# One transformer layer: modulated norms, attention, routed experts, final norm

A Trainium2 kernel in raw Bass, and a series of changes to it. Each change is traced through the code, then its result is given.

The kernel gives each engine its own instruction stream and orders the streams only by semaphore counts. The sync engine streams weight chunks through a ring of eight SBUF slots, and `PS` is one PSUM tensor of eight banks shared by all phases. Attention, the output projection and the router come first, with the modulation rows summed on the vector engine alongside. The 32 experts then run in groups of four: `gate_up` fills bank 0 or 1, `hid_transpose` bank 3, `down` banks 4 and 5, and `scatter` banks 6 and 7. `result` scales each expert's product into `yd`, `acc_add` adds the scattered rows to `acc`, and a last norm scales `acc`.

## The inputs

The reference program's inputs, by name, type and shape:

~~~text
x: float32 [1, 256, 2048]
c: float32 [1, 2048]
rel_bias: float32 [32, 32]
w_ada: float32 [1, 2048, 12288]
b_ada: float32 [1, 12288]
norm1_g: float32 [1, 2048]
norm2_g: float32 [1, 2048]
w_qkv: float32 [1, 2048, 4352]
attn_sinks: float32 [1, 16]
swa_out_g: float32 [1, 1024]
moba_out_g: float32 [1, 1024]
w_o: float32 [1, 2048, 2048]
w_group: float32 [1, 2048, 4]
b_group: float32 [1, 4]
w_expert_router: float32 [1, 2048, 32]
b_expert_router: float32 [1, 32]
w_gate: float32 [1, 32, 2048, 512]
w_up: float32 [1, 32, 2048, 512]
w_down: float32 [1, 32, 512, 2048]
final_g: float32 [2048]
~~~

## The kernel

This version passes the check below. Parts that the changes do not touch are left out, as marked.

~~~python
import math
from contextlib import ExitStack
import numpy as np
import concourse.bass as bass
from concourse import mybir
F32 = mybir.dt.float32
I32 = mybir.dt.int32
ALU = mybir.AluOpType
ACT = mybir.ActivationFunctionType
AX = mybir.AxisListType
P = 128
D = 2048
T = 256
H = T // P
KT = D // P
HD = 64
NHA, NHB = 16, 16
NH = NHA + NHB
KVA = 2
WINDOW = 128
BUCKETS = 32
MAX_DIST = 2048
G, EPG = 4, 8
E = G * EPG
FE = 512
NR = G + E
SLOTS = 64
EPS = 1e-6
NEG = -1e30
HIGH = 3.0e38
SCALE = 1.0 / math.sqrt(HD)
RING = 8
SLOT = 4096
CW = 256
QT = 4
QC = QT * P
COLS = [0, (NHA + 2 * KVA) * HD, (NHA + 2 * KVA + NHB) * HD, (NHA + 2 * KVA + 2 * NHB) * HD]
QKV_CHUNKS = QT * len(COLS) + 1
PE0 = 16
HALF = D // 2
SH1, SC1, G1, SH2, SC2, G2 = range(6)
UL = 384
EXP_CHUNKS = 6
def rel_bucket(dist):
    n = np.maximum(dist, 0)
    exact = BUCKETS // 2
    nf = np.maximum(n, 1).astype(np.float32)
    large = exact + (np.log(nf / np.float32(exact)) / np.float32(math.log(MAX_DIST / exact))
                     * np.float32(BUCKETS - exact)).astype(np.int32)
    return np.where(n < exact, n, np.minimum(large, BUCKETS - 1))
GROUP = ([(0, k) for k in range(4)] + [(1, k) for k in range(4)] + [(0, 4), (0, 5)] + [(2, k) for k in range(4)]
         + [(1, 4), (1, 5)] + [(3, k) for k in range(4)] + [(2, 4), (2, 5), (3, 4), (3, 5)])
GU_AT = [GROUP.index((i, 0)) for i in range(4)]
DN_AT = [GROUP.index((i, 4)) for i in range(4)]
GU_END = [k + 4 for k in GU_AT]
DN_END = [k + 2 for k in DN_AT]
C_ID, C_TRI, C_ONE = 0, P, 2 * P
C_IOTA = 3 * P
C_DG = C_IOTA + SLOTS
C_DE = C_DG + G
C_REV = C_DE + EPG
C_N = C_REV + P
PAIRS = 2 * T
ROUNDS = T // SLOTS
# ... lines 65 to 82 left out
HALVES = [(G1, 0), (G1, 1), (SC2, 0), (SC2, 1), (SH2, 0), (SH2, 1), (G2, 1), (G2, 0)]
LAST = QT + len(HALVES) - 1
IN_LOW = {QT, QT + 1, QT + 3, QT + 5, QT + 7}
BUFFER_BEFORE = {1: 0, 2: 1, 3: 2, QT + 1: QT, QT + 2: 3, QT + 3: QT + 1, QT + 4: QT + 2, QT + 5: QT + 3,
                 QT + 6: QT + 4, QT + 7: QT + 5}
def half_part(j):
    return QT + j
ROWS = ([(0, t) for t in range(KT)]
# ... lines 91 to 95 left out
ROW_NO = {row: n + 1 for n, row in enumerate(ROWS)}
SUMS = [0, 1, 2, half_part(0), 3, half_part(1), half_part(2), half_part(3), half_part(4), half_part(5)]
SUM_NO = {u: n + 1 for n, u in enumerate(SUMS)}
def stream_plan():
    order = []
    def add(kind, i, who, value):
        order.append((kind, i, len(order) % RING, who, value))
    def rows(u, *ks):
        for k in ks:
            add("rows", (u, k), "rows", ROW_NO[u, 4 * k + 3])
    def qkv(q, k):
        add("qkv", (q, k), "qkv", 4 * (4 * q + k + 1) if q < QT else 4 * 4 * QT + 1)
    def wo(g, half):
        if (g, half) == (0, 0):
            add("wo", (g, half), "pe", PE0)
        else:
            add("wo", (g, half), "wo", 4 * g + (2 * half + 2 if g else 4))
# ... lines 113 to 151 left out
def layer_kernel(nc, x, c, rel_bias, w_ada, b_ada, norm1_g, norm2_g, w_qkv, attn_sinks, swa_out_g,
# ... lines 153 to 164 left out
    u_scr = nc.dram_tensor("u_scr", [NH, UL], F32, kind="Internal").ap()
    m_scr = nc.dram_tensor("m_scr", [2 * KT, P], F32, kind="Internal").ap()
    with ExitStack() as ctx:
        def sb(name, n, dt=F32):
            return ctx.enter_context(nc.sbuf_tensor(name, [P, n], dt))
        def sem(name):
            return ctx.enter_context(nc.semaphore(name))
# ... lines 172 to 175 left out
        W = sb("W", 7424)
# ... lines 177 to 184 left out
        PS = ctx.enter_context(nc.psum_tensor("PS", [P, 8, 512], F32))
        def slot(s):
            return ring[:, s * SLOT:(s + 1) * SLOT]
# ... lines 188 to 196 left out
        VW = (KVA + NHB) * HD
# ... lines 198 to 201 left out
        L = W[:, o:o + 4 * 384].rearrange("p (b t) -> p b t", b=4)
        PT = W[:, o + 4 * 384:o + 8 * 384].rearrange("p (b t) -> p b t", b=4)
        Ls = [L[:, i] for i in range(4)]
        NL = len(Ls)
# ... lines 206 to 220 left out
        EQ = W[:, 2048:2560].rearrange("p (h n) -> p h n", h=H)
# ... lines 222 to 238 left out
        def small(n):
            at[0] += n
            assert at[0] <= 665
            return sm[:, at[0] - n:at[0]]
# ... lines 243 to 256 left out
        def rt(*dims):
            n = int(np.prod(dims))
            v = W[:, rt_at[0]:rt_at[0] + n]
            rt_at[0] += n
            names = "abc"[:len(dims)]
            if len(dims) == 1:
                return v
            spec = "p (" + " ".join(names) + ") -> p " + " ".join(names)
            return v.rearrange(spec, **dict(zip(names, dims)))
# ... lines 266 to 270 left out
        FG = (S0 + EXP_CHUNKS * E - RING) % RING
# ... lines 272 to 308 left out
        def on_ring(eng, kind, i):
            s, _, value = number[kind, i]
            eng.wait_ge(landed[s], value)
            return slot(s)
        def chain(eng, s):
            n = [0]
            def link(ins):
                n[0] += 1
                ins.then_inc(s, 1)
                eng.wait_ge(s, n[0])
            return link
        CPB = CW // P
        QB = 4 * QT
        EACH = [[2, 1, 2, 1, 2, 1, 2, 1, 2, 2, 1, 1, 1, 2, 2, 1]] * (QT - 1) + [[1, 2] * 7 + [1, 2]]
        X_AT = [18, 20, 22, 24, 26, 28]
        block = ctx.enter_context(nc.Block())
        def query(k, b):
            b0 = k * NHA // 2 + b * CPB
            return qT[:, b0:b0 + CPB, :].rearrange("p b (h t) -> p (b h) t", h=H)
        def backwards(ps):
            return bass.AP(ps.tensor, ps.offset + P - 1, [list(ps.ap[0]), [P, 2 * CPB], [-1, P]])
        def own_half(b, r):
            return kTb[64 * r:64 * r + 64, 4 * b + r:4 * b + r + 3:2, :]
        def half_rows(ps, r):
            return ps[64 * r:64 * r + 64, :].rearrange("p (b t) -> p b t", b=2)
        def value(b):
            return v_sb[:, b // 2, P + b % 2 * 512:P + b % 2 * 512 + 512]
        @block.sync
        def _(sp):
# ... lines 338 to 348 left out
            def read_by(sp, who, value):
                sp.wait_ge({"pe": pe_chunk, "qkv": qb_ps, "rows": rows_ok, "bias": lg_ok, "x": tx_ps, "wo": wo_ps}[who], value)
            def load(s, turn, dst, src):
                if turn > 1:
                    read_by(sp, *held[s][turn - 2])
                sp.dma_start(dst, src).then_inc(landed[s], 16)
            def expert_chunk(e, k, s):
                if k < 4:
                    v = (gate_v, up_v)[k % 2]
                    t0 = (k // 2) * (KT // 2)
                    return (slot(s).rearrange("p (t n) -> p t n", n=FE), v[e, :, t0:t0 + KT // 2, :])
                return (slot(s).rearrange("p (t n) -> p t n", n=D), down_v[e, :, 2 * (k - 4):2 * (k - 4) + 2, :])
            def expert_load(m):
                if m < RING:
                    read_by(sp, *held[m][-1])
                else:
                    sp.wait_ge(pe_chunk, PE0 + m - RING + 1)
                i, k = GROUP[m % 24]
                dst, src = expert_chunk(4 * (m // 24) + i, k, (S0 + m) % RING)
                sp.dma_start(dst, src).then_inc(landed[(S0 + m) % RING], 16)
# ... lines 369 to 410 left out
            def final_gain():
                sp.dma_start(fgb, bass.AP(final_g.tensor, final_g.offset, [[0, P], [1, D]])).then_inc(fg_in, 16)
            sp.wait_ge(pe_chunk, PE0 + EXP_CHUNKS * E - RING + 1)
            final_gain()
# ... lines 415 to 433 left out
        def _(pool):
            pool.dma_start(line, line_d).then_inc(line_in, 16)
            pool.dma_start(relb, rel_bias).then_inc(line_in, 16)
            pool.dma_start(sink, bass.AP(attn_sinks.tensor, attn_sinks.offset, [[0, P], [1, NHA]])).then_inc(small_in, 16)
            nc.gpsimd.memset(r12[:, KT * PAIRS:KT * PAIRS + SLOTS], 0.0).then_inc(pad_ok, 1)
            nc.gpsimd.memset(kTb, 0.0).then_inc(pad_ok, 1)
# ... lines 440 to 442 left out
            def add_square(b):
                i, n = divmod(b, KT // 2)
                if n:
                    pool.wait_ge(sq_ok, b + 1)
                    total = ysq[:, i * T:(i + 1) * T]
                    nc.gpsimd.tensor_tensor(total, total, sq[:, b % 2 * T:(b % 2 + 1) * T], ALU.add).then_inc(ysq_ok, 1)
                    pool.wait_ge(ysq_ok, b - i)
# ... lines 450 to 453 left out
            pool.wait_ge(y_ps, NH // 2)
            pool.dma_start(wr[:, :, 0:G], w_group[0].rearrange("(t p) n -> p t n", p=P)).then_inc(rw_in, 16)
            pool.dma_start(wr[:, :, G:NR], w_router[0].rearrange("(t p) n -> p t n", p=P)).then_inc(rw_in, 16)
            pool.dma_start(rb[:, 0:G], bass.AP(b_group.tensor, b_group.offset, [[0, P], [1, G]])).then_inc(rw_in, 16)
            pool.dma_start(rb[:, G:NR], bass.AP(b_router.tensor, b_router.offset, [[0, P], [1, E]])).then_inc(rw_in, 16)
            pool.wait_ge(yss_ps, 2)
            pool.dma_start(iota_pairs, cst_d[:, C_N:C_N + PAIRS]).then_inc(pairs_in, 16)
            pool.wait_ge(abT_ok, 1)
            pool.dma_start(m_scr, abT).then_inc(ab_out, 16)
            pool.wait_ge(ab_out, 16)
            flat = m_scr.rearrange("(s t) p -> s (t p)", s=2)
            for i in range(2):
                pool.dma_start(BA2[:, KT * i:KT * (i + 1)], flat[i].rearrange("(p t) -> p t", t=KT)).then_inc(ab2_in, 16)
            def windows(r, g):
                for i in range(4):
                    first = pool.value_load(base_i[0:1, bass.ds(E * r + 4 * g + i, 1)], min_val=0, max_val=PAIRS)
                    free = GU_END[i - 2] if i > 1 else GU_END[i + 2] - 24
                    pool.wait_ge(pe_chunk, PE0 + EXP_CHUNKS * E * r + 24 * g + free)
                    span = bass.AP(hTc.tensor, hTc.offset + first, [list(hTc.ap[0]), [PAIRS, KT], [1, SLOTS]])
                    nc.gpsimd.tensor_copy(hE[i % 2], span).then_inc(win_ok, 1)
# ... lines 474 to 486 left out
        def _(act):
            A = nc.scalar
# ... lines 489 to 495 left out
            act.wait_ge(ms_ok, 1)
            A.activation(rstd, rstd, ACT.Sqrt).then_inc(rt_ok, 1)
            for i in range(0, KT // 2, 2):
                act.wait_ge(tr_ps, i + 1)
                A.activation(hT[:, 2 * i:2 * i + 2, :], PS[:, i % 4, :].rearrange("p (k t) -> p k t", k=2),
                             ACT.Copy).then_inc(tr_act, 1)
            def affine(q):
                act.wait_ge(ab_ok, q + 1)
                if q == 0:
                    act.wait_ge(tr_act, KT // 4)
                    act.wait_ge(tr_dve, KT // 4)
                for t in (QT * q, QT * q + 2):
                    A.activation(hT[:, t, :], hT[:, t, :], ACT.Identity, scale=A1[:, t:t + 1],
                                 bias=B1[:, t:t + 1]).then_inc(aff_act, 1)
            affine(0)
            for k in range(4):
                if k == 3:
                    affine(1)
                for b in range(4):
# ... lines 515 to 517 left out
                    if k < 2:
                        A.activation(query(k, b), backwards(ps), ACT.Copy, scale=-SCALE).then_inc(qkv_ok, 1)
                    elif k == 2:
                        act.wait_ge(pad_ok, 3)
                        A.activation(own_half(b, 0), half_rows(ps, 0), ACT.Copy)
                        A.activation(own_half(b, 1), half_rows(ps, 1), ACT.Copy).then_inc(qkv_ok, 1)
                    else:
                        A.activation(value(b), ps, ACT.Copy).then_inc(qkv_ok, 1)
            affine(2)
            affine(3)
# ... lines 528 to 530 left out
            for g in range(KVA):
                for r in range(2):
                    A.activation(kTa[64 * r:64 * r + 64, 2 * g + r, :], ps[64 * g:64 * g + 64, 0:T], ACT.Copy)
            A.activation(v_sb[:, :, 0:P], ps[:, T:2 * T].rearrange("p (h n) -> p h n", h=H), ACT.Copy).then_inc(qkv_ok, 1)
            def exps(h):
                act.wait_ge(lg_ok, h + 1)
# ... lines 537 to 544 left out
            def pt_evac(h):
                act.wait_ge(pt_ps, h + 1)
                if h >= 4:
                    act.wait_ge(y_ps, (h - 4) // 2 + 1)
                A.activation(PT[:, h % 4, :], PS[:, 2 + h % 2, 0:384], ACT.Copy).then_inc(pt_ok, 1)
            def squares(b):
                act.wait_ge(y_ok, b + 1)
# ... lines 552 to 558 left out
            def x_evac(j):
                act.wait_ge(tx_ps, j + 1)
                A.activation(x1T[:, 2 * j:2 * j + 2, :], PS[:, 7, :].rearrange("p (b t) -> p b t", b=2),
                             ACT.Copy).then_inc(xT_ok, 1)
            act.wait_ge(small_in, 16)
            for h in range(NH + 7):
# ... lines 565 to 572 left out
                if h == NH:
                    A.activation(dmy, dmy, ACT.Sqrt)
                if h == NH + 1:
                    act.wait_ge(yms_ok, 1)
                    A.activation(rowsA, rowsA, ACT.Sqrt).then_inc(yrt_ok, 1)
            for j in range(len(X_AT), KT // 2):
                x_evac(j)
            act.wait_ge(yms_ok, 2)
            A.activation(rowsB, rowsB, ACT.Sqrt).then_inc(yrt_ok, 1)
            for n in range(KT):
                act.wait_ge(x1T_ok, n + 1)
                if n == 0:
                    A.activation(sqsum, x1T[:, n, :], ACT.Square).then_inc(sqx_ok, 1)
                else:
                    if n >= 5:
                        act.wait_ge(sqs_ok, n - 4)
                    A.activation(sqt[:, n % 4, :], x1T[:, n, :], ACT.Square).then_inc(sqx_ok, 1)
            act.wait_ge(ab2_ps, 1)
            A.activation(abT, PS[0:2 * KT, 5, 0:P], ACT.Copy).then_inc(abT_ok, 1)
            act.wait_ge(ms_ok, 2)
            A.activation(rstd, rstd, ACT.Sqrt).then_inc(rt_ok, 1)
            A.activation(dmy, dmy, ACT.Exp)
            act.wait_ge(rl_ps, 1)
            A.activation(lgT, PS[0:NR, 4, 0:T], ACT.Copy).then_inc(rl_ok, 1)
            def tokens_evac(i):
                h, n0 = i // 4, i % 4 * 512
                act.wait_ge(tk_ps, i + 1)
                A.activation(x1[:, h, n0:n0 + 512], PS[:, i % 4, :], ACT.Copy).then_inc(x1_ok, 1)
            for i in range(3):
                tokens_evac(i)
            act.wait_ge(ge_in, 1)
            A.activation(R_ge, R_ge, ACT.Exp).then_inc(ge_ok, 1)
            tokens_evac(3)
            tokens_evac(4)
            act.wait_ge(e2_in, 1)
            A.activation(R_e2, R_e2, ACT.Exp).then_inc(e2_ok, 1)
            tokens_evac(5)
            act.wait_ge(cnt_ps, 1)
            A.activation(cntT, PS[0:E, 6, 0:P], ACT.Copy).then_inc(cnt_ok, 1)
            tokens_evac(6)
            tokens_evac(7)
# ... lines 614 to 619 left out
            for b in range(4):
                A.activation(g2b[:, 512 * b:512 * b + 512], PS[:, 4 + b, :], ACT.Copy).then_inc(fin_ok, 1)
            def selT_evac(p):
                act.wait_ge(st_ps, p + 1)
                A.activation(selT, PS[:, 2, 0:T], ACT.Copy).then_inc(selT_ok, 1)
            def expert_group(q):
                def exp_gate(i):
                    act.wait_ge(pe_chunk, PE0 + 24 * q + GU_END[i])
                    if i:
                        act.wait_ge(hid_ok, 4 * q + i)
                    A.activation(ex, PS[:, i % 2, 0:T], ACT.Exp, scale=-1.0).then_inc(ex_ok, 1)
                def hidT_evac(i):
                    act.wait_ge(hd_ps, 4 * q + i + 1)
                    A.activation(hidT, PS[:, 3, 0:T].rearrange("p (b n) -> p b n", b=2), ACT.Copy).then_inc(hidT_ok, 1)
                exp_gate(0)
                selT_evac(2 * q)
                exp_gate(1)
                hidT_evac(0)
                exp_gate(2)
                hidT_evac(1)
                exp_gate(3)
                hidT_evac(2)
                selT_evac(2 * q + 1)
                hidT_evac(3)
            with act.Fori(0, E // 4) as g:
                expert_group(g)
            act.wait_ge(routed, 1)
            n_over = act.value_load(ovi[0:1, 0:1], min_val=0, max_val=1)
            with act.If(n_over > 0):
                with act.Fori(1, ROUNDS) as r:
                    with act.Fori(0, E // 4) as g:
                        expert_group(E // 4 * r + g)
                act.wait_ge(acc_ok, 4 * E * ROUNDS + 1)
            for h in range(H):
                for ch in range(4):
                    act.wait_ge(acc_ok, 8 * (E // 2 - 1) + 4 * h + ch + 2)
                    A.activation(sqr, acc[:, h, 512 * ch:512 * ch + 512], ACT.Square,
                                 accum_out=part[:, h, ch:ch + 1]).then_inc(f_ms, 1)
                    act.wait_ge(f_ms, 4 * h + ch + 1)
                act.wait_ge(f_rt, h + 1)
                A.activation(rstd[:, h:h + 1], rstd[:, h:h + 1], ACT.Sqrt).then_inc(f_r, 1)
        @block.vector
        def _(dve):
            V = nc.vector
            link = chain(dve, v_ch)
            def mean_sq(dst, src, n):
                link(V.tensor_scalar(dst, src, 1.0 / n, EPS, ALU.mult, ALU.add))
            dve.wait_ge(silu_e, 1)
            link(V.tensor_scalar_add(cE, cE, 1.0))
            link(V.reciprocal(cE, cE))
            V.tensor_tensor(cT, cT, cE, ALU.mult).then_inc(silu_c, 1)
            dve.wait_ge(u_ps, 1)
            V.tensor_tensor(u_sb, PS[0:NH, 7, 0:UL], line[:, UL:2 * UL], ALU.add).then_inc(u_ok, 1)
            row_at = [0]
            def row():
                u, t = ROWS[row_at[0]]
                w = on_ring(dve, "rows", (u, t // 4)).rearrange("p (t n) -> p t n", t=4)[:, t % 4]
                total = acc_of[u in IN_LOW]
                if t == 0:
                    if u in BUFFER_BEFORE:
                        dve.wait_ge(sum_ps, SUM_NO[BUFFER_BEFORE[u]])
                    ins = V.tensor_scalar(total, w, cT[:, 0:1], None, ALU.mult)
                else:
                    dve.wait_ge(rows_ok, ROW_NO[u, t - 1])
                    ins = V.scalar_tensor_tensor(total, w, cT[:, t:t + 1], total, ALU.mult, ALU.add)
                ins.then_inc(rows_ok, 1)
                row_at[0] += 1
            def shift_scale(q):
# ... lines 688 to 697 left out
                for t in (QT * q + 1, QT * q + 3):
                    V.tensor_scalar(hT[:, t, :], hT[:, t, :], A1[:, t:t + 1], B1[:, t:t + 1], ALU.mult,
                                    ALU.add).then_inc(aff_dve, 1)
            def columns(j):
                pt_, half = HALVES[j]
                n = SUM_NO[half_part(j)]
                dst = {G1: g1c, SC2: A2n, SH2: B2n}[pt_][:, 8 * half:8 * half + 8]
                dve.wait_ge(sum_ps, n)
                V.tensor_tensor(dst, PS[:, 5, 384:392], dst, ALU.add).then_inc(sum_ok, 1)
                dve.wait_ge(sum_ok, n)
                if pt_ == SC2:
                    link(V.tensor_tensor(dst, dst, g2n[:, 8 * half:8 * half + 8], ALU.mult))
# ... lines 710 to 731 left out
            for h in range(H):
                V.tensor_scalar(idr[:, h * P:(h + 1) * P], ident, rstd[:, h:h + 1], None, ALU.mult).then_inc(id_ok, 1)
            for _ in range(2):
                row()
# ... lines 736 to 763 left out
            def logits(h):
# ... lines 765 to 767 left out
                B = on_ring(dve, "bias", h // 16).rearrange("p (h k) -> p h k", h=16)[:, h % 16, :]
# ... lines 769 to 774 left out
            def normalise(h):
                dve.wait_ge(p_ok, h + 1)
                Lh = Ls[h % NL]
                if h < NHA:
                    link(V.tensor_tensor(psum_[:, h, :], psum_[:, h, :], esink[:, h, :], ALU.add))
                link(V.reciprocal(rden[:, h, :], psum_[:, h, :]))
                V.tensor_scalar(Lh[:, 0:T], Lh[:, 0:T], rden[:, h, 0:1], None, ALU.mult)
                V.tensor_scalar(Lh[:, T:384], Lh[:, T:384], rden[:, h, 1:2], None, ALU.mult).then_inc(pn_ok, 1)
            def y_evac(b):
                dve.wait_ge(y_ps, b + 1)
                V.tensor_copy(yT[:, b, :], PS[:, 4 + b % 2, 0:T]).then_inc(y_ok, 1)
# ... lines 786 to 795 left out
            def normal_y(b, scale, ok):
                V.scalar_tensor_tensor(yT[:, b, :], yT[:, b, :], goT[:, b:b + 1], scale, ALU.mult, ALU.mult).then_inc(ok, 1)
            dve.wait_ge(yrt_ok, 1)
            link(V.reciprocal(rowsA, rowsA))
            for b in range(KT // 2):
                normal_y(b, rowsA, ynA_ok)
            dve.wait_ge(yss_ps, 2)
            V.tensor_scalar(rowsB, PS[:, 6, T:2 * T], 1.0 / (NHA * HD), EPS, ALU.mult, ALU.add).then_inc(yms_ok, 1)
            dve.wait_ge(yrt_ok, 2)
            link(V.reciprocal(rowsB, rowsB))
            for b in range(KT // 2, KT):
                normal_y(b, rowsB, ynB_ok)
            def residual(g):
                for n in range(4 * g, 4 * g + 4):
                    dve.wait_ge(wo_ps, n + 1)
                    dve.wait_ge(xT_ok, n // 2 + 1)
                    V.scalar_tensor_tensor(x1T[:, n, :], PS[:, n % 4, 0:T], g1c[:, n:n + 1],
                                           x1T[:, n, :], ALU.mult, ALU.add).then_inc(x1T_ok, 1)
                for n in range(max(1, 4 * g), 4 * g + 4):
                    dve.wait_ge(sqx_ok, n + 1)
                    if n > 1:
                        dve.wait_ge(sqs_ok, n - 1)
                    V.tensor_tensor(sqsum, sqsum, sqt[:, n % 4, :], ALU.add).then_inc(sqs_ok, 1)
            for g in range(4):
                if g == 1:
                    dve.wait_ge(ynA_ok, KT // 2)
                    dve.wait_ge(ynB_ok, KT // 2)
                for _ in range(KT):
                    row()
                if g == 2:
                    columns(4)
                if g == 3:
                    columns(5)
                    bw_t = wrB.rearrange("p (e t) -> p t e", t=KT)
                    link(V.tensor_tensor(bw_t, wr, B2n.unsqueeze(2).to_broadcast([P, KT, NR]), ALU.mult))
                    V.reduce_sum(bw, wrB.rearrange("p (e t) -> p e t", t=KT), axis=AX.X).then_inc(bw_ok, 1)
                residual(g)
                if g == 1:
                    columns(3)
                    dve.wait_ge(rw_in, 64)
                    V.tensor_tensor(wrA, wr, A2n.unsqueeze(2).to_broadcast([P, KT, NR]), ALU.mult).then_inc(wrA_ok, 1)
            dve.wait_ge(bw_ps, 1)
            link(V.tensor_tensor(rbs, PS[:, 6, 0:NR], rb, ALU.add))
            dve.wait_ge(ss_ps, 1)
            V.tensor_scalar(rstd, PS[:, 7, 0:H], 1.0 / D, EPS, ALU.mult, ALU.add).then_inc(ms_ok, 1)
            link(V.memset(posx[:, :, E:E + 4], -1.0))
            link(V.memset(gatex[:, :, E:E + 4], 0.0))
            dve.wait_ge(rt_ok, 2)
            link(V.reciprocal(rstd, rstd))
            dve.wait_ge(rt_ps, 1)
            for h in range(H):
                link(V.scalar_tensor_tensor(R_lg[:, h], PS[:, 5, h * NR:(h + 1) * NR], rstd[:, h:h + 1], rbs, ALU.mult, ALU.add))
            def first_largest(dst, val, desc, n, top, tmp):
                link(V.reduce_max(top, val, axis=AX.X))
                link(V.tensor_tensor(tmp, val, top.unsqueeze(2).to_broadcast([P, H, n]), ALU.is_equal))
                link(V.tensor_tensor(tmp, tmp, desc.unsqueeze(1).to_broadcast([P, H, n]), ALU.mult))
                link(V.reduce_max(R_m, tmp, axis=AX.X))
                link(V.tensor_tensor(dst, tmp, R_m.unsqueeze(2).to_broadcast([P, H, n]), ALU.is_equal))
            grp = R_lg[:, :, 0:G]
            first_largest(R_goh, grp, cst[:, C_DG:C_DG + G], G, R_gm, R_t4)
            V.tensor_tensor(R_ge, grp, R_gm.unsqueeze(2).to_broadcast([P, H, G]), ALU.subtract).then_inc(ge_in, 1)
            for h in range(H):
                link(V.tensor_tensor(R_x[:, h], R_lg[:, h, G:NR].rearrange("p (g e) -> p g e", g=G),
                                     R_goh[:, h].unsqueeze(2).to_broadcast([P, G, EPG]), ALU.mult))
                link(V.reduce_sum(R_in[:, h], R_x[:, h].rearrange("p g e -> p e g"), axis=AX.X))
            desc = cst[:, C_DE:C_DE + EPG]
# ... lines 862 to 866 left out
            def by_group(dst, val):
                for h in range(H):
                    ins = V.tensor_tensor(dst[:, h].rearrange("p (g e) -> p g e", g=G),
                                          R_goh[:, h].unsqueeze(2).to_broadcast([P, G, EPG]),
                                          val[:, h].unsqueeze(1).to_broadcast([P, G, EPG]), ALU.mult)
                return ins
# ... lines 873 to 909 left out
            def build_sel(g, n):
                shape = [P, 4, SLOTS]
                for h in range(H):
                    pos4 = posx[:, h, bass.ds(4 * g, 4)].unsqueeze(2).to_broadcast(shape)
                    V.tensor_tensor(EQ[:, h].rearrange("p (e s) -> p e s", e=4), pos4,
                                    iota.unsqueeze(1).to_broadcast(shape), ALU.is_equal).then_inc(eq_ok, 1)
                dve.wait_ge(eq_ok, 2 * n + 2)
                for h in range(H):
                    gt4 = gatex[:, h, bass.ds(4 * g, 4)].unsqueeze(2).to_broadcast(shape)
                    V.tensor_tensor(selg[:, h].rearrange("p (e s) -> p e s", e=4),
                                    EQ[:, h].rearrange("p (e s) -> p e s", e=4), gt4, ALU.mult).then_inc(sel_ok, 1)
            def acc_add(p):
                for k in range(2 * 4):
                    h, ch = k // 4, k % 4
                    dve.wait_ge(sc_ps, 8 * p + k + 1)
                    a = acc[:, h, 512 * ch:512 * ch + 512]
                    V.tensor_tensor(a, a, PS[:, 6 + k % 2, :], ALU.add).then_inc(acc_ok, 1)
            def silu_up(g, i):
                dve.wait_ge(ex_ok, 4 * g + i + 1)
                V.tensor_scalar_add(ex, ex, 1.0).then_inc(silu_st, 1)
                dve.wait_ge(silu_st, 12 * g + 3 * i + 1)
                V.reciprocal(ex, ex).then_inc(silu_st, 1)
                dve.wait_ge(silu_st, 12 * g + 3 * i + 2)
                V.tensor_tensor(ex, ex, PS[:, i % 2, 0:T], ALU.mult).then_inc(silu_st, 1)
                dve.wait_ge(silu_st, 12 * g + 3 * i + 3)
                if i:
                    dve.wait_ge(hd_ps, 4 * g + i)
                V.tensor_tensor(hid, ex, PS[:, i % 2, T:2 * T], ALU.mult).then_inc(hid_ok, 1)
            def result(g, i):
                dve.wait_ge(pe_chunk, PE0 + 24 * g + DN_END[i])
                ydv = yd.rearrange("p (i q n) -> p i q n", i=2, q=2)
                g2v = g2b.rearrange("p (i q n) -> p i q n", i=2, q=2)
                for q in range(2):
                    rows = slice(64 * q, 64 * q + 64)
                    V.tensor_tensor(ydv[64 * (i % 2):64 * (i % 2) + 64, :, q, :], PS[rows, 4:6, :],
                                    g2v[rows, :, q, :], ALU.mult).then_inc(yd_ok, 1)
            build_sel(0, 0)
            for t in range(1, KT, 2):
                row()
                row()
                dve.wait_ge(ga_ps, t + 1)
                if t == 1:
                    dve.wait_ge(ab2_in, 32)
                V.tensor_scalar(hTc[:, t, :], PS[:, t % 4, :], A2[:, t:t + 1], B2[:, t:t + 1], ALU.mult,
                                ALU.add).then_inc(hg_dve, 1)
            assert row_at[0] == len(ROWS)
            dve.wait_ge(fin_ok, 4)
            def expert_group(g, q, n):
                silu_up(q, 0)
                silu_up(q, 1)
                result(q, 0)
                silu_up(q, 2)
                result(q, 1)
                acc_add(2 * q)
                silu_up(q, 3)
                result(q, 2)
                dve.wait_ge(st_ps, 2 * q + 2)
                build_sel(g + 1, n + 1)
                result(q, 3)
                acc_add(2 * q + 1)
# ... lines 970 to 973 left out
                with dve.Fori(1, ROUNDS) as r:
                    V.tensor_scalar(posx, posx, -float(SLOTS), None, ALU.add).then_inc(shift_ok, 1)
                    dve.wait_ge(shift_ok, r)
                    build_sel(0, (E // 4 + 1) * r)
                    with dve.Fori(0, E // 4) as g:
                        expert_group(g, E // 4 * r + g, (E // 4 + 1) * r + g)
                dve.wait_ge(fg_in, 32)
            dve.wait_ge(fg_in, 16)
            for h in range(H):
                dve.wait_ge(f_ms, 4 * h + 4)
                link(V.reduce_sum(ssum[:, h:h + 1], part[:, h, 0:4], axis=AX.X))
                V.tensor_scalar(rstd[:, h:h + 1], ssum[:, h:h + 1], 1.0 / D, EPS, ALU.mult, ALU.add).then_inc(f_rt, 1)
                dve.wait_ge(f_r, h + 1)
                link(V.reciprocal(rstd[:, h:h + 1], rstd[:, h:h + 1]))
                for n0 in (0, D // 2):
                    a = acc[:, h, n0:n0 + D // 2]
                    V.scalar_tensor_tensor(a, a, rstd[:, h:h + 1], fgb[:, n0:n0 + D // 2], ALU.mult, ALU.mult).then_inc(o_ok, 1)
        @block.tensor
        def _(pe):
            mm = nc.tensor.matmul
            pe.wait_ge(line_in, 32)
            mm(PS[0:NH, 7, 0:UL], relb, line[:, 0:UL], start=True, stop=True).then_inc(u_ps, 1)
            def transposes():
                for i in range(KT // 2):
                    if i >= 4:
# ... lines 999 to 1008 left out
            pe.wait_ge(cst_in, 16)
            mm(PS[:, 5, 0:8 * KT], vrow, ident, start=True, stop=True).then_inc(vec_ps, 1)
            pe.wait_ge(id_ok, H)
            pe.wait_ge(x_in, 16)
            transposes()
            def column_sums(u):
                pe.wait_ge(rows_ok, ROW_NO[u, KT - 1])
                if u:
                    pe.wait_ge(sum_ok, SUM_NO[u] - 1)
                total, bank = acc_of[u in IN_LOW], 4 if u < QT else 5
                for j in range(2 * QT):
                    last = mm(PS[:, bank, 384 + j:384 + j + 1], total[:, j * P:(j + 1) * P], ones[:, 0:1], start=True, stop=True)
                last.then_inc(sum_ps, 1)
# ... lines 1022 to 1062 left out
            def scores(h):
                if h >= 2:
                    pe.wait_ge(lg_ok, h - 1)
                k = kTa[:, 2 * (h // (NHA // KVA)) + h % 2, :] if h < NHA else kTb[:, h - NHA, :]
                mm(PS[:, h % 2, 0:T], qT[:, h // 2, P:T], k, start=True, stop=True)
                mm(PS[:, h % 2, T:384], qT[:, h // 2, 0:P], k[:, 0:P], start=True, stop=True).then_inc(s_ps, 1)
            def transpose_p(h):
                pe.wait_ge(pn_ok, h + 1)
                if h >= 2:
                    pe.wait_ge(pt_ok, h - 1)
                for k in range(3):
                    last = nc.tensor.transpose(PS[:, 2 + h % 2, k * P:(k + 1) * P], Ls[h % NL][:, k * P:(k + 1) * P], rev)
                last.then_inc(pt_ps, 1)
# ... lines 1076 to 1086 left out
            def turn_x(j):
                xs = on_ring(pe, "x", 0).rearrange("p (h n) -> p h n", h=H)
                if j:
                    pe.wait_ge(xT_ok, j)
                for r in range(2):
                    for h in range(H):
                        t = 2 * j + r
                        last = nc.tensor.transpose(PS[:, 7, r * T + h * P:r * T + (h + 1) * P],
                                                   xs[:, h, t * P:(t + 1) * P], ident)
                last.then_inc(tx_ps, 1)
            def square_sum(i):
                pe.wait_ge(sq_ok, KT // 2 * i + 1)
                pe.wait_ge(ysq_ok, (KT // 2 - 1) * (i + 1))
                mm(PS[:, 6, i * T:(i + 1) * T], ones, ysq[:, i * T:(i + 1) * T], start=True, stop=True).then_inc(yss_ps, 1)
# ... lines 1101 to 1111 left out
            def router_part(n):
                pe.wait_ge(x1T_ok, n + 1)
                return mm(PS[0:NR, 4, 0:T], wrA[:, n, :], x1T[:, n, :], start=(n == 0), stop=(n == KT - 1))
            for half in range(2):
                w = on_ring(pe, "wo", (0, half)).rearrange("p (t n) -> p t n", t=KT // 2)
                for b in range(4):
# ... lines 1118 to 1122 left out
                    if half:
                        last.then_inc(wo_ps, 1)
                    elif b == 3:
                        last.then_inc(pe_chunk, PE0)
# ... lines 1127 to 1130 left out
            for g in range(1, 4):
                for half in range(2):
                    w = on_ring(pe, "wo", (g, half)).rearrange("p (t n) -> p t n", t=KT)
                    for b in range(2):
                        n = 4 * g + 2 * half + b
                        pe.wait_ge(x1T_ok, n - 3)
                        for k in range(KT):
                            last = mm(PS[:, n % 4, 0:T], w[:, k, b * P:(b + 1) * P], yT[:, k, :],
                                      start=(k == 0), stop=(k == KT - 1))
                        last.then_inc(wo_ps, 1)
                    if half == 0:
                        column_sums(half_part(2 + g))
                if g == 2:
                    pe.wait_ge(wrA_ok, 1)
                    for n in range(8):
                        router_part(n)
            pe.wait_ge(bw_ok, 1)
            mm(PS[:, 6, 0:NR], ones, bw, start=True, stop=True).then_inc(bw_ps, 1)
            nc.tensor.transpose(PS[0:2 * KT, 5, 0:P], cols[:, 5 * KT:7 * KT], ident).then_inc(ab2_ps, 1)
            for n in range(8, KT):
                last = router_part(n)
            last.then_inc(rl_ps, 1)
            pe.wait_ge(sqs_ok, KT - 1)
            for h in range(H):
                last = mm(PS[:, 7, h:h + 1], sqsum[:, h * P:(h + 1) * P], ones[:, 0:1], start=True, stop=True)
            last.then_inc(ss_ps, 1)
            def turn_tokens(i):
                h, t = i // 4, i % 4 * 4
                if i >= 4:
                    pe.wait_ge(x1_ok, i - 3)
                for r in range(4):
                    last = nc.tensor.transpose(PS[:, i % 4, r * P:(r + 1) * P], x1T[:, t + r, h * P:(h + 1) * P], ident)
                last.then_inc(tk_ps, 1)
            turn_tokens(0)
            pe.wait_ge(rl_ok, 1)
            for h in range(H):
                last = mm(PS[:, 5, h * NR:(h + 1) * NR], lgT[:, h * P:(h + 1) * P], ident[0:NR, 0:NR], start=True, stop=True)
            last.then_inc(rt_ps, 1)
            for i in range(1, 6):
# ... lines 1170 to 1192 left out
            def chunk_at(g, m):
                s = (S0 + m) % RING
                pe.wait_ge(landed[s], BEFORE[s] + 16 * (1 + (S0 + m) // RING) + 48 * g)
                return s
            def scatter(p):
                pe.wait_ge(selT_ok, p + 1)
                pe.wait_ge(yd_ok, 4 * p + 4)
                for k in range(8):
                    h, ch = k // 4, k % 4
                    pe.wait_ge(acc_ok, 8 * p + max(1, k))
                    mm(PS[:, 6 + k % 2, :], selT[:, h * P:(h + 1) * P], yd[:, 512 * ch:512 * ch + 512],
                       start=True, stop=True).then_inc(sc_ps, 1)
            def sel_transpose(p, pi):
                for h in range(H):
                    last = nc.tensor.transpose(PS[:, 2, h * P:(h + 1) * P], selg[:, h, pi * P:(pi + 1) * P], ident)
                last.then_inc(st_ps, 1)
            def gate_up(g, i):
                pe.wait_ge(win_ok, 4 * g + i + 1)
                for half in range(2):
                    s = chunk_at(g, GU_AT[i] + 2 * half)
                    chunk_at(g, GU_AT[i] + 2 * half + 1)
                    w = ring[:, s * SLOT:(s + 2) * SLOT].rearrange("p (m t n) -> p m t n", m=2, n=FE)
                    for t in range(KT // 2):
                        k = half * (KT // 2) + t
                        for j in range(2):
                            last = mm(PS[64 * j:64 * j + 64, i % 2, :].rearrange("p (m n) -> p m n", m=2),
                                      hE[i % 2][:, k], w[:, :, t, 256 * j:256 * j + 256],
                                      start=(k == 0), stop=(k == KT - 1))
                    last.then_inc(pe_chunk, 2)
            def expert_group(g, n):
                def hid_transpose(i):
                    pe.wait_ge(hid_ok, 4 * g + i + 1)
                    for b in range(2):
                        last = nc.tensor.transpose(PS[:, 3, b * P:(b + 1) * P], hid[:, b * P:(b + 1) * P], ident)
                    last.then_inc(hd_ps, 1)
                def down(i):
                    pe.wait_ge(hidT_ok, 4 * g + i + 1)
                    if i % 2:
                        pe.wait_ge(yd_ok, 8 * g + 2 * i)
                    for j in range(2):
                        w = slot(chunk_at(g, DN_AT[i] + j)).rearrange("p (b n) -> p b n", b=2)
                        for b in range(2):
                            for i2 in range(2):
                                for q in range(2):
                                    ch = 2 * i2 + q
                                    last = mm(PS[64 * q:64 * q + 64, 4 + i2, :], hidT[:, b, 64 * j:64 * j + 64],
                                              w[:, b, 512 * ch:512 * ch + 512], start=(j + b == 0), stop=(j + b == 2))
                        last.then_inc(pe_chunk, 1)
                pe.wait_ge(sel_ok, 2 * n + 2)
                sel_transpose(2 * g, 0)
                gate_up(g, 1)
                hid_transpose(0)
                down(0)
                gate_up(g, 2)
                hid_transpose(1)
                down(1)
                gate_up(g, 3)
                hid_transpose(2)
                scatter(2 * g)
                sel_transpose(2 * g + 1, 1)
                down(2)
                hid_transpose(3)
                down(3)
                scatter(2 * g + 1)
            gate_up(0, 0)
            pe.wait_ge(rows_ok, len(ROWS))
            pe.wait_ge(brow_in, 16)
            for b in range(4):
                mm(PS[:, 4 + b, :], ones, g2b[:, 512 * b:512 * b + 512], start=True, stop=False)
                last = mm(PS[:, 4 + b, :], ones[0:1, :], brow[:, 512 * b:512 * b + 512], start=False, stop=True)
            last.then_inc(fin_ps, 1)
            pe.wait_ge(fin_ok, 4)
            with pe.Fori(0, E // 4 - 1) as g:
                expert_group(g, g)
                gate_up(g + 1, 0)
            expert_group(E // 4 - 1, E // 4 - 1)
            pe.wait_ge(routed, 1)
            n_over = pe.value_load(ovi[0:1, 0:1], min_val=0, max_val=1)
            with pe.If(n_over > 0):
                with pe.Fori(1, ROUNDS) as r:
                    gate_up(E // 4 * r, 0)
                    with pe.Fori(0, E // 4 - 1) as g:
                        expert_group(E // 4 * r + g, (E // 4 + 1) * r + g)
                        gate_up(E // 4 * r + g + 1, 0)
                    expert_group(E // 4 * r + E // 4 - 1, (E // 4 + 1) * r + E // 4 - 1)
_INS = ['x', 'c', 'rel_bias', 'w_ada', 'b_ada', 'norm1_g', 'norm2_g', 'w_qkv', 'attn_sinks', 'swa_out_g',
        'moba_out_g', 'w_o', 'w_group', 'b_group', 'w_expert_router', 'b_expert_router', 'w_gate', 'w_up',
        'w_down', 'final_g']
def kernel(**inputs):
# ... lines 1282 to 1291 left out
    for name, a in arrays.items():
        args.append(nc.dram_tensor(name, a.shape, _mybir.dt.from_np(a.dtype), kind="ExternalInput").ap())
    shape = arrays["in_x"].shape
    args.append(nc.dram_tensor("out_0", shape, _mybir.dt.float32, kind="ExternalOutput").ap())
# ... lines 1296 to 1299 left out
~~~

## The check

Each version is built for the chip and then run in the instruction-level simulator with its race detector on. The run must end, and the outputs must be finite and agree with the reference within bounds. A version can fail by a data race (a PSUM bank conflict among them), a semaphore race, a deadlock, NaN or inf, wrong values, a read of memory that it has not written, or a refusal by the build. The simulator fills memory that was never written with NaN and refuses most reads of bytes that still belong to an earlier tile.

## Change 1, to the kernel above

~~~diff
--- before.py
+++ after.py
@@ -589,11 +589,11 @@
                     A.activation(sqt[:, n % 4, :], x1T[:, n, :], ACT.Square).then_inc(sqx_ok, 1)
             act.wait_ge(ab2_ps, 1)
             A.activation(abT, PS[0:2 * KT, 5, 0:P], ACT.Copy).then_inc(abT_ok, 1)
+            act.wait_ge(rl_ps, 1)
+            A.activation(lgT, PS[0:NR, 4, 0:T], ACT.Copy).then_inc(rl_ok, 1)
             act.wait_ge(ms_ok, 2)
             A.activation(rstd, rstd, ACT.Sqrt).then_inc(rt_ok, 1)
             A.activation(dmy, dmy, ACT.Exp)
-            act.wait_ge(rl_ps, 1)
-            A.activation(lgT, PS[0:NR, 4, 0:T], ACT.Copy).then_inc(rl_ok, 1)
             def tokens_evac(i):
                 h, n0 = i // 4, i % 4 * 512
                 act.wait_ge(tk_ps, i + 1)
@@ -637,8 +637,8 @@
                 hidT_evac(0)
                 exp_gate(2)
                 hidT_evac(1)
+                hidT_evac(2)
                 exp_gate(3)
-                hidT_evac(2)
                 selT_evac(2 * q + 1)
                 hidT_evac(3)
             with act.Fori(0, E // 4) as g:
@@ -650,12 +650,14 @@
                     with act.Fori(0, E // 4) as g:
                         expert_group(E // 4 * r + g)
                 act.wait_ge(acc_ok, 4 * E * ROUNDS + 1)
+            A.activation(dmy, dmy, ACT.Sqrt)
             for h in range(H):
                 for ch in range(4):
                     act.wait_ge(acc_ok, 8 * (E // 2 - 1) + 4 * h + ch + 2)
                     A.activation(sqr, acc[:, h, 512 * ch:512 * ch + 512], ACT.Square,
                                  accum_out=part[:, h, ch:ch + 1]).then_inc(f_ms, 1)
                     act.wait_ge(f_ms, 4 * h + ch + 1)
+            for h in range(H):
                 act.wait_ge(f_rt, h + 1)
                 A.activation(rstd[:, h:h + 1], rstd[:, h:h + 1], ACT.Sqrt).then_inc(f_r, 1)
         @block.vector
@@ -937,11 +939,12 @@
                 V.tensor_tensor(hid, ex, PS[:, i % 2, T:2 * T], ALU.mult).then_inc(hid_ok, 1)
             def result(g, i):
                 dve.wait_ge(pe_chunk, PE0 + 24 * g + DN_END[i])
+                bank = 0 if i == 3 else 4
                 ydv = yd.rearrange("p (i q n) -> p i q n", i=2, q=2)
                 g2v = g2b.rearrange("p (i q n) -> p i q n", i=2, q=2)
                 for q in range(2):
                     rows = slice(64 * q, 64 * q + 64)
-                    V.tensor_tensor(ydv[64 * (i % 2):64 * (i % 2) + 64, :, q, :], PS[rows, 4:6, :],
+                    V.tensor_tensor(ydv[64 * (i % 2):64 * (i % 2) + 64, :, q, :], PS[rows, bank:bank + 2, :],
                                     g2v[rows, :, q, :], ALU.mult).then_inc(yd_ok, 1)
             build_sel(0, 0)
             for t in range(1, KT, 2):
@@ -983,6 +986,7 @@
                 dve.wait_ge(f_ms, 4 * h + 4)
                 link(V.reduce_sum(ssum[:, h:h + 1], part[:, h, 0:4], axis=AX.X))
                 V.tensor_scalar(rstd[:, h:h + 1], ssum[:, h:h + 1], 1.0 / D, EPS, ALU.mult, ALU.add).then_inc(f_rt, 1)
+            for h in range(H):
                 dve.wait_ge(f_r, h + 1)
                 link(V.reciprocal(rstd[:, h:h + 1], rstd[:, h:h + 1]))
                 for n0 in (0, D // 2):
@@ -1227,15 +1231,16 @@
                     last.then_inc(hd_ps, 1)
                 def down(i):
                     pe.wait_ge(hidT_ok, 4 * g + i + 1)
-                    if i % 2:
-                        pe.wait_ge(yd_ok, 8 * g + 2 * i)
+                    bank = 0 if i == 3 else 4
+                    if i == 1:
+                        pe.wait_ge(yd_ok, 8 * g + 2)
                     for j in range(2):
                         w = slot(chunk_at(g, DN_AT[i] + j)).rearrange("p (b n) -> p b n", b=2)
                         for b in range(2):
                             for i2 in range(2):
                                 for q in range(2):
                                     ch = 2 * i2 + q
-                                    last = mm(PS[64 * q:64 * q + 64, 4 + i2, :], hidT[:, b, 64 * j:64 * j + 64],
+                                    last = mm(PS[64 * q:64 * q + 64, bank + i2, :], hidT[:, b, 64 * j:64 * j + 64],
                                               w[:, b, 512 * ch:512 * ch + 512], start=(j + b == 0), stop=(j + b == 2))
                         last.then_inc(pe_chunk, 1)
                 pe.wait_ge(sel_ok, 2 * n + 2)
@@ -1246,9 +1251,9 @@
                 gate_up(g, 2)
                 hid_transpose(1)
                 down(1)
-                gate_up(g, 3)
                 hid_transpose(2)
                 scatter(2 * g)
+                gate_up(g, 3)
                 sel_transpose(2 * g + 1, 1)
                 down(2)
                 hid_transpose(3)
~~~

The change moves the `lgT` copy and `hidT_evac(2)` earlier, splits the final norm loops, preloads Sqrt, puts `down(3)` in banks 0 and 1, and runs `scatter(2 * g)` before `gate_up(g, 3)`. Two things are to be checked: whether `down(2)` starts only after `result` has read `down(1)` from banks 4 and 5, and whether `gate_up(g + 1, 0)` writes bank 0 only after `result(q, 3)` reads it.

`result` raises `yd_ok` twice per expert, so in group g a count of 8g + 4 covers `result(q, 0)` and `result(q, 1)`. The tensor engine now issues `down(1)`, `hid_transpose(2)`, `scatter(2 * g)`, `gate_up(g, 3)`, `sel_transpose(2 * g + 1, 1)`, then `down(2)`. With p = 2g, `pe.wait_ge(yd_ok, 4 * p + 4)` asks for 8g + 4, and `down(2)` stands behind it, so banks 4 and 5 have been read. `result(q, 1)` needs `pe_chunk` at `PE0` + 24g + 16, which `down(1)` reaches before the scatter, so the wait is met.

`down(3)` takes banks 0 and 1 after `hid_transpose(3)` has waited for `hid_ok` at 4g + 4, when `silu_up` has read both for the last time. `result(q, 3)` reads `bank:bank + 2` with bank 0 and brings `yd_ok` to 8g + 8. `scatter(2 * g + 1)` waits for 8g + 8, and `gate_up(g + 1, 0)` follows it on the same engine.

`hidT_evac(2)` needs `hd_ps` from `hid_transpose(2)`, which now precedes `gate_up(g, 3)`. In the split norm the eight squares wait on nothing from `f_rt`.

Verdict: it passes the check.

Result: the version passed the check.

## Change 2, to the kernel above

This one passes the check and is taken as given; a later change starts from it.

~~~diff
--- before.py
+++ after.py
@@ -805,35 +805,37 @@
             link(V.reciprocal(rowsB, rowsB))
             for b in range(KT // 2, KT):
                 normal_y(b, rowsB, ynB_ok)
-            def residual(g):
-                for n in range(4 * g, 4 * g + 4):
-                    dve.wait_ge(wo_ps, n + 1)
-                    dve.wait_ge(xT_ok, n // 2 + 1)
-                    V.scalar_tensor_tensor(x1T[:, n, :], PS[:, n % 4, 0:T], g1c[:, n:n + 1],
-                                           x1T[:, n, :], ALU.mult, ALU.add).then_inc(x1T_ok, 1)
-                for n in range(max(1, 4 * g), 4 * g + 4):
-                    dve.wait_ge(sqx_ok, n + 1)
-                    if n > 1:
-                        dve.wait_ge(sqs_ok, n - 1)
-                    V.tensor_tensor(sqsum, sqsum, sqt[:, n % 4, :], ALU.add).then_inc(sqs_ok, 1)
-            for g in range(4):
-                if g == 1:
+            def residual(n):
+                dve.wait_ge(wo_ps, n + 1)
+                dve.wait_ge(xT_ok, n // 2 + 1)
+                V.scalar_tensor_tensor(x1T[:, n, :], PS[:, n % 4, 0:T], g1c[:, n:n + 1], x1T[:, n, :], ALU.mult,
+                                       ALU.add).then_inc(x1T_ok, 1)
+            def sum_square(n):
+                dve.wait_ge(sqx_ok, n + 1)
+                if n > 1:
+                    dve.wait_ge(sqs_ok, n - 1)
+                V.tensor_tensor(sqsum, sqsum, sqt[:, n % 4, :], ALU.add).then_inc(sqs_ok, 1)
+            for n in range(KT):
+                if n == 4:
                     dve.wait_ge(ynA_ok, KT // 2)
                     dve.wait_ge(ynB_ok, KT // 2)
-                for _ in range(KT):
+                for _ in range(4):
                     row()
-                if g == 2:
+                residual(n)
+                if n > 1:
+                    sum_square(n - 1)
+                if n == 6:
+                    columns(3)
+                    dve.wait_ge(rw_in, 64)
+                    V.tensor_tensor(wrA, wr, A2n.unsqueeze(2).to_broadcast([P, KT, NR]), ALU.mult).then_inc(wrA_ok, 1)
+                if n == 10:
                     columns(4)
-                if g == 3:
+                if n == 14:
                     columns(5)
                     bw_t = wrB.rearrange("p (e t) -> p t e", t=KT)
                     link(V.tensor_tensor(bw_t, wr, B2n.unsqueeze(2).to_broadcast([P, KT, NR]), ALU.mult))
                     V.reduce_sum(bw, wrB.rearrange("p (e t) -> p e t", t=KT), axis=AX.X).then_inc(bw_ok, 1)
-                residual(g)
-                if g == 1:
-                    columns(3)
-                    dve.wait_ge(rw_in, 64)
-                    V.tensor_tensor(wrA, wr, A2n.unsqueeze(2).to_broadcast([P, KT, NR]), ALU.mult).then_inc(wrA_ok, 1)
+            sum_square(KT - 1)
             dve.wait_ge(bw_ps, 1)
             link(V.tensor_tensor(rbs, PS[:, 6, 0:NR], rb, ALU.add))
             dve.wait_ge(ss_ps, 1)
~~~

## Change 3, on top of change 2

~~~diff
--- before.py
+++ after.py
@@ -589,11 +589,11 @@
                     A.activation(sqt[:, n % 4, :], x1T[:, n, :], ACT.Square).then_inc(sqx_ok, 1)
             act.wait_ge(ab2_ps, 1)
             A.activation(abT, PS[0:2 * KT, 5, 0:P], ACT.Copy).then_inc(abT_ok, 1)
+            act.wait_ge(rl_ps, 1)
+            A.activation(lgT, PS[0:NR, 4, 0:T], ACT.Copy).then_inc(rl_ok, 1)
             act.wait_ge(ms_ok, 2)
             A.activation(rstd, rstd, ACT.Sqrt).then_inc(rt_ok, 1)
             A.activation(dmy, dmy, ACT.Exp)
-            act.wait_ge(rl_ps, 1)
-            A.activation(lgT, PS[0:NR, 4, 0:T], ACT.Copy).then_inc(rl_ok, 1)
             def tokens_evac(i):
                 h, n0 = i // 4, i % 4 * 512
                 act.wait_ge(tk_ps, i + 1)
@@ -656,6 +656,7 @@
                     A.activation(sqr, acc[:, h, 512 * ch:512 * ch + 512], ACT.Square,
                                  accum_out=part[:, h, ch:ch + 1]).then_inc(f_ms, 1)
                     act.wait_ge(f_ms, 4 * h + ch + 1)
+            for h in range(H):
                 act.wait_ge(f_rt, h + 1)
                 A.activation(rstd[:, h:h + 1], rstd[:, h:h + 1], ACT.Sqrt).then_inc(f_r, 1)
         @block.vector
@@ -939,11 +940,12 @@
                 V.tensor_tensor(hid, ex, PS[:, i % 2, T:2 * T], ALU.mult).then_inc(hid_ok, 1)
             def result(g, i):
                 dve.wait_ge(pe_chunk, PE0 + 24 * g + DN_END[i])
+                bank = 0 if i == 3 else 4
                 ydv = yd.rearrange("p (i q n) -> p i q n", i=2, q=2)
                 g2v = g2b.rearrange("p (i q n) -> p i q n", i=2, q=2)
                 for q in range(2):
                     rows = slice(64 * q, 64 * q + 64)
-                    V.tensor_tensor(ydv[64 * (i % 2):64 * (i % 2) + 64, :, q, :], PS[rows, 4:6, :],
+                    V.tensor_tensor(ydv[64 * (i % 2):64 * (i % 2) + 64, :, q, :], PS[rows, bank:bank + 2, :],
                                     g2v[rows, :, q, :], ALU.mult).then_inc(yd_ok, 1)
             build_sel(0, 0)
             for t in range(1, KT, 2):
@@ -985,6 +987,7 @@
                 dve.wait_ge(f_ms, 4 * h + 4)
                 link(V.reduce_sum(ssum[:, h:h + 1], part[:, h, 0:4], axis=AX.X))
                 V.tensor_scalar(rstd[:, h:h + 1], ssum[:, h:h + 1], 1.0 / D, EPS, ALU.mult, ALU.add).then_inc(f_rt, 1)
+            for h in range(H):
                 dve.wait_ge(f_r, h + 1)
                 link(V.reciprocal(rstd[:, h:h + 1], rstd[:, h:h + 1]))
                 for n0 in (0, D // 2):
@@ -1229,15 +1232,16 @@
                     last.then_inc(hd_ps, 1)
                 def down(i):
                     pe.wait_ge(hidT_ok, 4 * g + i + 1)
-                    if i % 2:
-                        pe.wait_ge(yd_ok, 8 * g + 2 * i)
+                    bank = 0 if i == 3 else 4
+                    if i == 1:
+                        pe.wait_ge(yd_ok, 8 * g + 2)
                     for j in range(2):
                         w = slot(chunk_at(g, DN_AT[i] + j)).rearrange("p (b n) -> p b n", b=2)
                         for b in range(2):
                             for i2 in range(2):
                                 for q in range(2):
                                     ch = 2 * i2 + q
-                                    last = mm(PS[64 * q:64 * q + 64, 4 + i2, :], hidT[:, b, 64 * j:64 * j + 64],
+                                    last = mm(PS[64 * q:64 * q + 64, bank + i2, :], hidT[:, b, 64 * j:64 * j + 64],
                                               w[:, b, 512 * ch:512 * ch + 512], start=(j + b == 0), stop=(j + b == 2))
                         last.then_inc(pe_chunk, 1)
                 pe.wait_ge(sel_ok, 2 * n + 2)
@@ -1248,9 +1252,9 @@
                 gate_up(g, 2)
                 hid_transpose(1)
                 down(1)
-                gate_up(g, 3)
                 hid_transpose(2)
                 scatter(2 * g)
+                gate_up(g, 3)
                 sel_transpose(2 * g + 1, 1)
                 down(2)
                 hid_transpose(3)
~~~

The change copies `lgT` before the `rstd` square root, splits the final norm loops, moves `down(3)` to banks 0 and 1, and puts `gate_up(g, 3)` after `scatter(2 * g)`. Two things are to be checked: whether `result(q, 3)` has read banks 0 and 1 before `gate_up(g + 1, 0)` writes, and whether `exp_gate(3)` ahead of `hidT_evac(2)` leaves no wait cycle with the new tensor-engine order.

`result(q, 3)` waits for `pe_chunk` at `PE0` + 24q + 24, past both halves of `down(3)`, and reads banks 0 and 1. Each `result` raises `yd_ok` twice, so its reads bring the count to 8q + 8. `scatter(2 * g + 1)` has p = 2g + 1 and waits for 4p + 4 = 8g + 8; `gate_up(g + 1, 0)` comes after it on the tensor engine. Both banks are read before they are written again. In the same way `down(2)` stands behind the wait for 8g + 4 in `scatter(2 * g)`.

`exp_gate(3)` waits for `pe_chunk` at `PE0` + 24q + 20 and `hid_ok` at 4q + 3. `silu_up(q, 2)` gives the latter. For the former, the tensor engine passes `hid_transpose(2)`, `scatter(2 * g)` and `gate_up(g, 3)`; the first wait for `hidT_ok` at 4g + 3 is in `down(2)`, after them. The scatter needs `selT_evac(2 * q)` and `result(q, 1)`, and `acc_add(2 * q)` precedes `silu_up(q, 3)`. Nothing up to `gate_up(g, 3)` needs `hidT_evac(2)`, whose `hd_ps` count is then already present, so no circle forms.

Verdict: it passes the check.

Result: the version passed the check.

## Change 4, to the kernel above

~~~diff
--- before.py
+++ after.py
@@ -587,13 +587,13 @@
                     if n >= 5:
                         act.wait_ge(sqs_ok, n - 4)
                     A.activation(sqt[:, n % 4, :], x1T[:, n, :], ACT.Square).then_inc(sqx_ok, 1)
-            act.wait_ge(ab2_ps, 1)
-            A.activation(abT, PS[0:2 * KT, 5, 0:P], ACT.Copy).then_inc(abT_ok, 1)
             act.wait_ge(ms_ok, 2)
             A.activation(rstd, rstd, ACT.Sqrt).then_inc(rt_ok, 1)
             A.activation(dmy, dmy, ACT.Exp)
             act.wait_ge(rl_ps, 1)
             A.activation(lgT, PS[0:NR, 4, 0:T], ACT.Copy).then_inc(rl_ok, 1)
+            act.wait_ge(ab2_ps, 1)
+            A.activation(abT, PS[0:2 * KT, 6, P:2 * P], ACT.Copy).then_inc(abT_ok, 1)
             def tokens_evac(i):
                 h, n0 = i // 4, i % 4 * 512
                 act.wait_ge(tk_ps, i + 1)
@@ -1146,7 +1146,7 @@
                         router_part(n)
             pe.wait_ge(bw_ok, 1)
             mm(PS[:, 6, 0:NR], ones, bw, start=True, stop=True).then_inc(bw_ps, 1)
-            nc.tensor.transpose(PS[0:2 * KT, 5, 0:P], cols[:, 5 * KT:7 * KT], ident).then_inc(ab2_ps, 1)
+            nc.tensor.transpose(PS[0:2 * KT, 6, P:2 * P], cols[:, 5 * KT:7 * KT], ident).then_inc(ab2_ps, 1)
             for n in range(8, KT):
                 last = router_part(n)
             last.then_inc(rl_ps, 1)
~~~

The change moves the transpose that feeds `abT` from bank 5 to columns `P:2 * P` of bank 6 and makes the `abT` copy follow the `lgT` copy. Two things are to be checked: whether that transpose may share bank 6 with the `bw` product that the vector engine reads into `rbs`, and whether later writes to banks 5 and 6 stay ordered with the moved `abT` copy.

`mm(PS[:, 6, 0:NR], ones, bw, start=True, stop=True).then_inc(bw_ps, 1)` is followed directly by the moved transpose, which writes bank 6, partitions 0 to 31, columns 128 to 255. The vector engine waits `dve.wait_ge(bw_ps, 1)` and reads `PS[:, 6, 0:NR]` on all 128 partitions into `rbs`. `bw_ps` counts the product alone. The engine's earlier `wo_ps` waits belong to matmuls before the transpose, and its `ss_ps` wait comes after the read. Nothing orders the transpose and that read.

The columns are disjoint, but the Trainium skill's page "PSUM — Partial Sum Buffer" states that two engines in one bank and one 32-partition quadrant at once collide whatever bytes they touch, and the hardware does not arbitrate. Partitions 0 to 31 of bank 6 are such a place.

In the lines shown, the later users hold. The `rt_ps` products in bank 5 wait for `rl_ok`, and the `abT` copy no longer reads that bank. The copy itself waits for `ab2_ps` and stands behind `ms_ok` at 2, raised after `rbs`. The transpose against the `rbs` read remains unordered.

Verdict: it fails with a data race.

Result: the version failed with a data race.

~~~text
PsumBankConflict: PSUM bank conflict (core 0): DVE READ(PS) and the earlier PE WRITE(PS) both use PSUM bank 6, partitions 0-31, and nothing orders them: the earlier instruction is PE instruction #1166 and engine DVE is only synchronized with PE instructions through #1165. Two engines may not access one 2048-byte PSUM bank within the same 32-partition quadrant at the same time, reads included and whether or not their bytes overlap (here partitions 0-31 on PE and 0-127 on DVE): the bank is one single-ported RAM per partition and the hardware does not arbitrate. On trn2 the NEFF runs to completion and NRT reports TRAINIUM_NC_ERROR_TYPE_PSUM_COLLISION (NRT_EXEC_COMPLETED_WITH_ERR, code 1004), a colliding read can return corrupted data and a colliding Activation or DVE write is mostly dropped; measured for every pairing of a PE write, an Activation read or write and a DVE read or write in one block, clean across quadrants and across banks. Order the two with a semaphore wait, or put them on different banks. (neuron-cc's scheduler fences such pairs, in a pass concourse does not run; Tile serializes the accesses to each PSUM bank.)
[cut]
~~~

## Change 5, on top of change 3

~~~diff
--- before.py
+++ after.py
@@ -637,8 +637,8 @@
                 hidT_evac(0)
                 exp_gate(2)
                 hidT_evac(1)
+                hidT_evac(2)
                 exp_gate(3)
-                hidT_evac(2)
                 selT_evac(2 * q + 1)
                 hidT_evac(3)
             with act.Fori(0, E // 4) as g:
@@ -650,6 +650,7 @@
                     with act.Fori(0, E // 4) as g:
                         expert_group(E // 4 * r + g)
                 act.wait_ge(acc_ok, 4 * E * ROUNDS + 1)
+            A.activation(dmy, dmy, ACT.Sqrt)
             for h in range(H):
                 for ch in range(4):
                     act.wait_ge(acc_ok, 8 * (E // 2 - 1) + 4 * h + ch + 2)
@@ -945,7 +946,7 @@
                 g2v = g2b.rearrange("p (i q n) -> p i q n", i=2, q=2)
                 for q in range(2):
                     rows = slice(64 * q, 64 * q + 64)
-                    V.tensor_tensor(ydv[64 * (i % 2):64 * (i % 2) + 64, :, q, :], PS[rows, bank:bank + 2, :],
+                    V.tensor_tensor(ydv[64 * (i % 2):64 * (i % 2) + 64, :, q, :], PS[rows, 4:6, :],
                                     g2v[rows, :, q, :], ALU.mult).then_inc(yd_ok, 1)
             build_sel(0, 0)
             for t in range(1, KT, 2):
@@ -987,7 +988,6 @@
                 dve.wait_ge(f_ms, 4 * h + 4)
                 link(V.reduce_sum(ssum[:, h:h + 1], part[:, h, 0:4], axis=AX.X))
                 V.tensor_scalar(rstd[:, h:h + 1], ssum[:, h:h + 1], 1.0 / D, EPS, ALU.mult, ALU.add).then_inc(f_rt, 1)
-            for h in range(H):
                 dve.wait_ge(f_r, h + 1)
                 link(V.reciprocal(rstd[:, h:h + 1], rstd[:, h:h + 1]))
                 for n0 in (0, D // 2):
~~~

The change moves `hidT_evac(2)` ahead of `exp_gate(3)`, preloads Sqrt, makes `result` read banks 4 and 5 for every expert, and merges the vector engine's final norm loops. Two things are to be checked: whether the merged loop's waits on `f_ms` and `f_r` can all be met by the scalar engine's split loops, and whether `result(q, 3)` reads the banks that `down(3)` writes.

The scalar engine runs eight squares, raising `f_ms` to 8 and waiting only for `acc_ok` and its own `f_ms`; then it waits for `f_rt` at 1 and 2. The merged vector loop waits for `f_ms` at 4, raises `f_rt` to 1 and waits for `f_r` at 1. The `acc_add` calls stand ahead of the norm on the vector engine, so the squares finish, the scalar engine finds `f_rt` at 1 and raises `f_r`. The second trip uses 8, 2 and 2 alike. All these waits are met.

`down(3)` keeps `bank = 0 if i == 3 else 4` and writes banks 0 and 1. `result(q, 3)` waits for `pe_chunk` at `PE0` + 24q + 24 and then reads `PS[rows, 4:6, :]`, whose last writer is `down(2)`. Rows 64 to 127 of `yd` receive the third expert's product in place of the fourth's, and `scatter(2 * g + 1)` spreads it over the fourth expert's tokens with the fourth expert's gates.

Every count still matches, so nothing races or stops. In each of eight groups one expert in four contributes a stranger's output, and the values are wrong.

Verdict: it gives wrong values.

Result: the version gave wrong values.

~~~text
output 0 (1, 256, 2048): relative error 6.415e-01 (under 2e-2 is asked for); farthest at (0, 73, 1080): 44.74907302856445 for -46.18854904174805
~~~

## Change 6, on top of change 3

~~~diff
--- before.py
+++ after.py
@@ -594,6 +594,8 @@
             act.wait_ge(ms_ok, 2)
             A.activation(rstd, rstd, ACT.Sqrt).then_inc(rt_ok, 1)
             A.activation(dmy, dmy, ACT.Exp)
+            act.wait_ge(rl_ps, 1)
+            A.activation(lgT, PS[0:NR, 4, 0:T], ACT.Copy).then_inc(rl_ok, 1)
             def tokens_evac(i):
                 h, n0 = i // 4, i % 4 * 512
                 act.wait_ge(tk_ps, i + 1)
@@ -637,8 +639,8 @@
                 hidT_evac(0)
                 exp_gate(2)
                 hidT_evac(1)
+                hidT_evac(2)
                 exp_gate(3)
-                hidT_evac(2)
                 selT_evac(2 * q + 1)
                 hidT_evac(3)
             with act.Fori(0, E // 4) as g:
@@ -650,6 +652,7 @@
                     with act.Fori(0, E // 4) as g:
                         expert_group(E // 4 * r + g)
                 act.wait_ge(acc_ok, 4 * E * ROUNDS + 1)
+            A.activation(dmy, dmy, ACT.Sqrt)
             for h in range(H):
                 for ch in range(4):
                     act.wait_ge(acc_ok, 8 * (E // 2 - 1) + 4 * h + ch + 2)
~~~

The change adds a second copy into `lgT` with another `rl_ok` increment after the Exp preload, moves `hidT_evac(2)` ahead of `exp_gate(3)`, and preloads Sqrt before the final norm. Two things are to be checked: whether `hidT_evac(2)` can get its `hd_ps` count before `exp_gate(3)` runs, and whether every write of `lgT` is ordered before the tensor engine's reads released by `rl_ok`.

`hidT_evac(2)` waits for `hd_ps` at 4q + 3, raised by `hid_transpose(2)`. The tensor engine issues that directly after `down(1)`, ahead of `scatter(2 * g)` and `gate_up(g, 3)`. It needs `hid_ok` at 4g + 3 from `silu_up(q, 2)`, which needs `exp_gate(2)`; `down(1)` needs `hidT_evac(1)`. Both stand earlier on the scalar engine, so the count arrives without `exp_gate(3)`.

The first `lgT` copy raises `rl_ok` to 1. After `turn_tokens(0)` the tensor engine passes `pe.wait_ge(rl_ok, 1)`, and the two `rt_ps` matmuls read `lgT`. The scalar engine then waits for `ms_ok` at 2, which the vector engine raises after `ss_ps`. On the tensor engine `ss_ps` comes before `turn_tokens(0)`, and so before those matmuls. The added `rl_ps` wait is met by an increment older still.

Thus the second copy writes `lgT` with nothing placing it after the matmuls' reads; no wait on `rt_ps` precedes it. It repeats the source `PS[0:NR, 4, 0:T]`, but the detector rejects the unordered write even where a chip would read the same numbers.

Verdict: it fails with a data race.

Result: the version failed with a data race.

~~~text
RaceCondition: Single-core race (core 0)
WRITE(W) without proper synchronization with prior op READ(W) which is PE instruction #1181, but this WRITE is only synchronized with PE instructions through #1176.
Prior Instruction I-5133 :  PE Matmult wait:S[rl_ok]>=1 out=[dt.float32@PS_set+2560:[[4096, 128], [1, 36]]] in=[dt.float32@cst_set:[[588, 36], [1, 36]], dt.float32@W_set+5056:[[7424, 36], [1, 128]]] start_tensor_calc=True stop_tensor_calc=True tile_size=(64, 128) tile_position=(0, 0) 
Current Instruction I-1507 : ACT Activation wait:S[rl_ps]>=1 out=[dt.float32@W_set+5056:[[7424, 36], [1, 256]]] in=[dt.float32@PS_set+2048:[[4096, 36], [1, 256]], 0, 1, 0] func=ActivationFunctionType.Copy  update:S[rl_ok]++1
~~~
